# A change to a kernel

A Trainium2 kernel in raw Bass. Each change is traced through the code before it is run; then its result is given, and at the end why.

## The inputs

From the reference program:

~~~python
D_MODEL = 1024
BATCH = 1
SEQ = 256
DEPTH = 2
GDN_HEADS = 4
GDN_DK = 64
GDN_DV = 64
GDN_QK_W = GDN_HEADS * GDN_DK
GDN_V_W = GDN_HEADS * GDN_DV
GDN_QKV_W = 2 * GDN_QK_W + GDN_V_W
GDN_CONV = 4
GDN_CHUNK = 64
S5_WIDTH = 256
S5_GROUP_CH = 16
S5_GROUPS = S5_WIDTH // S5_GROUP_CH
S5_STATE = 64
DIFF_HEADS = 4
DIFF_DQK = 64
DIFF_DV = 2 * DIFF_DQK
DIFF_QK_W = DIFF_HEADS * 2 * DIFF_DQK
DIFF_V_W = DIFF_HEADS * DIFF_DV
Q_BLOCK = 128
MIX_WIDTH = GDN_V_W + S5_WIDTH + DIFF_V_W
IN_SIZES = (GDN_QKV_W, GDN_V_W, GDN_HEADS, GDN_HEADS, S5_WIDTH, DIFF_QK_W, DIFF_QK_W, DIFF_V_W)
IN_WIDTH = sum(IN_SIZES)
PEER_HEADS = 8
PEER_DQ = 128
PEER_DHALF = PEER_DQ // 2
N_KEYS = 128
N_EXPERTS = N_KEYS * N_KEYS
PEER_TOPK = 16
PEER_BLOCK = 128
NORM_EPS = 1e-6
kernel_name = "hybrid_gdn_s5_diffattn_peer"
~~~

The reference program's inputs, by name, type and shape:

~~~text
x: float32 [1, 256, 1024]
norm1_g: float32 [2, 1024]
w_in: float32 [2, 1024, 2824]
gdn_conv_w: float32 [2, 4, 768]
gdn_a_log: float32 [2, 4]
gdn_dt_bias: float32 [2, 4]
gdn_norm_g: float32 [2, 64]
s5_lambda_re: float32 [2, 16, 64]
s5_lambda_im: float32 [2, 16, 64]
s5_b_re: float32 [2, 16, 64, 16]
s5_b_im: float32 [2, 16, 64, 16]
s5_c_re: float32 [2, 16, 16, 64]
s5_c_im: float32 [2, 16, 16, 64]
s5_d: float32 [2, 256]
s5_log_step: float32 [2, 16]
s5_glu_w: float32 [2, 256, 512]
s5_glu_b: float32 [2, 512]
diff_lq1: float32 [2, 64]
diff_lk1: float32 [2, 64]
diff_lq2: float32 [2, 64]
diff_lk2: float32 [2, 64]
diff_norm_g: float32 [2, 128]
w_out: float32 [2, 1024, 1024]
norm2_g: float32 [2, 1024]
peer_wq: float32 [2, 1024, 1024]
peer_keys: float32 [2, 8, 2, 128, 64]
peer_u: float32 [2, 16384, 1024]
peer_v: float32 [2, 16384, 1024]
final_g: float32 [1024]
~~~

## The kernel

This version passes the check below. Parts that the changes do not touch are left out, as marked.

~~~python
from contextlib import ExitStack
import numpy as np
import concourse.bass as bass
from concourse import mybir
P = 128
D = 1024
KT = D // P
SEQ = 256
TB = SEQ // P
DEPTH = 2
HEADS = 4
DK = 64
CONV = 4
QKV = 3 * HEADS * DK
CT = QKV // P
# ... lines 16 to 26 left out
GELU = float(np.sqrt(2.0 / np.pi))
# ... lines 28 to 38 left out
CHUNKS += [(f"{b}{n}", half) for b in "qk" for n in range(2) for half in range(2)] + [("glu", 0)]
CHUNKS += [(f"out{b}", half) for half in (1, 0) for b in range(4)]
CHUNKS += [(f"wq{b}", half) for b in range(4) for half in range(2)]
# ... lines 42 to 49 stand in the diff
FIRST_USE = {name: n for n, name in enumerate(FIRST_LOADS)}
NI = DEPTH * TB
NP = NI * PH // 2
PAIR = 2 * TOPK
URING, VRING, WRING = 7, 11, 4
# ... lines 55 to 63 left out
U_GROWS = PAIR * LAST_BLOCK + 8
V_GROWS = PAIR * LAST_BLOCK - 16
# ... lines 66 to 71 stand in the diff
    at, out = 0, {}
    for name, n in pairs:
# ... lines 74 to 84 left out
LEVELS = 7
# ... lines 86 to 89 left out
def ring_loads():
    last, count, loads = {}, [0] * WRING, {}
# ... lines 92 to 98 left out
RING_LOADS = ring_loads()
class Signal:
    def __init__(self, sem, per, base):
        self.sem, self.per, self.base = sem, per, base
# ... lines 103 to 124 left out
def _build(nc, ctx, x, w_blocks, cols_d, rows_d, keys_d, u_tab, v_tab, cst_d, fin_d, out):
    def sb(name, shape, dt=F32):
        return ctx.enter_context(nc.sbuf_tensor(name, shape, dt))[(slice(None),) * len(shape)]
    def signal(name, per=1, base=None):
        return Signal(ctx.enter_context(nc.semaphore(name)), per, per if base is None else base)
    def bc(a, shape):
        return a.broadcast_to(shape)
    h = sb("h", [P, TB, D])
    hn = sb("hn", [P, D])
    hnT = sb("hnT", [P, KT, P])
# ... lines 135 to 142 left out
    raw = sb("raw", [P, CT, P + CONV - 1])
    keyT = sb("keyT", [P, 3, 2, P])
    zbuf = sb("zbuf", [P, 256])
    zg = sb("zg", [P, 256])
    vbuf = sb("vbuf", [P, TB, 512])
    kT = sb("kT", [P, HEADS, SEQ])
    uT = sb("uT", [P, 2, P])
# ... lines 150 to 159 left out
    def col(name):
        return cols[:, COLS[name][0]:COLS[name][1]]
    def row(name):
        return rows[:, ROWS[name][0]:ROWS[name][1]]
    def const(name):
        return cst[:, CST[name][0]:CST[name][1]]
    ident, tri, negT, negq, perm = const("ident"), const("tri"), const("negT"), const("negq"), const("perm")
    zeros, two0, qmask = const("zeros"), const("two0"), const("qmask")
    zq = cst[:, CST["zeros"][0]:CST["negq"][1]]
    lev = const("lev").rearrange("p (l i) -> p l i", l=LEVELS)
    iota = const("iota")
    ones = cst[0:1, CST["tri"][0]:CST["tri"][1]]
    def heads4(a):
        return a.rearrange("p (h i) -> p h i", h=HEADS)
    places = [gd[:, 512 * i:512 * i + 512] for i in range(8)]
    LT, QK, XM, ML0, ML1, TIT, dec, TI = (heads4(m) for m in places)
    ltqk = gd[:, 0:1024].rearrange("p (k h i) -> p k h i", k=2, h=HEADS)
    MLs = (ML0, ML1)
    convm = gd[:, 0:3072].rearrange("p (n i) -> p n i", n=CT * CONV)
    gbc = TI
    nat = raw.rearrange("p c t -> p (c t)")[:, 0:QKV]
# ... lines 181 to 183 left out
    convd = keyT[:, :, :, :].rearrange("p k g t -> p (k g) t")
# ... lines 185 to 211 left out
    (stp, xr, th, zz, em1, kk_, s2, c2, t0, t1, t2, sin1, cosm1, are, aim, kre, kim, mag) = (tiny(8) for _ in range(18))
# ... lines 213 to 215 left out
    ab = tiny(8)
    tail = tiny(3 * CT).rearrange("p (c t) -> p c t", c=CT)
    beta, hbeta, gg, ga, gb_, ea, ngc, eg = (tiny(4) for _ in range(8))
    qkn, gss, dss = tiny(8), tiny(4), tiny(4)
    nlam, lsum = tiny(1), tiny(2)
# ... lines 221 to 239 left out
    jk = tiny(64)
    ps = ctx.enter_context(nc.psum_tensor("ps", [P, 8, 512], F32))
# ... lines 242 to 258 left out
    rstd_ready = signal("rstd_ready", 1, 1)
# ... lines 260 to 269 stand in the diff
    sines_ready = signal("sines_ready")
    tables_ready = signal("tables_ready")
    lam_sum = signal("lam_sum")
    lam_exp = signal("lam_exp")
    a_pre = signal("a_pre")
    a_ln = signal("a_ln")
    g_ready = signal("g_ready")
    gbc_ready = signal("gbc_ready")
    gcum_done = signal("gcum_done")
    ngc_ready = signal("ngc_ready")
    dec_ready = signal("dec_ready")
# ... lines 281 to 283 left out
    y_done = signal("y_done", 4)
    y_ready = signal("y_ready", 4, 0)
    y_arg = signal("y_arg")
    y_tanh = signal("y_tanh")
    yT_ready = signal("yT_ready")
    glu_tanh = signal("glu_tanh")
    glu_out = signal("glu_out")
    conv_done = signal("conv_done", 2)
    conv_tanh = signal("conv_tanh", 2)
    silu_ready = signal("silu_ready", 2)
    z_tanh = signal("z_tanh")
    nat_done = signal("nat_done", 1, 2)
    nat_ss = signal("nat_ss")
    qk_ready = signal("qk_ready")
# ... lines 298 to 321 left out
    att_exp = signal("att_exp")
    att_rz = signal("att_rz")
    att_p1 = signal("att_p1")
    pd_ready = signal("pd_ready")
    pT_done = signal("pT_done")
    pT_ready = signal("pT_ready")
# ... lines 328 to 340 left out
    cols_in, rows_in, c_in, keys_in, lev_in = (signal(f"{n}_in") for n in ("cols", "rows", "c", "keys", "lev"))
# ... lines 342 to 345 left out
    bu0_read = signal("bu0_read")
    yc_ready = signal("yc_ready")
# ... lines 348 to 403 left out
    probs0 = uring[:, 0, :].rearrange("p (h m k) -> p h m k", h=HEADS, m=2)
    pT0 = uring[:, 1, 0:512].rearrange("p (g q) -> p g q", g=4)
    aos0 = uring[:, 1, 512:1024]
    s5y0 = uring[:, 2, 0:256].rearrange("p (c t) -> p c t", c=2)
    s5w0 = uring[:, 2, 256:512].rearrange("p (c t) -> p c t", c=2)
# ... lines 409 to 415 left out
    warm = gd[:, 0:512]
# ... lines 417 to 487 left out
        for half in range(2):
# ... lines 489 to 493 left out
    def _(pe):
        def mm(o, a, b, start=True):
            return nc.tensor.matmul(o, a, b, start=start, stop=True, skip_group_check=True)
        def turn(o, a):
            return nc.tensor.transpose(o, a, ident)
# ... lines 499 to 503 left out
        def chunk_in(i, name, half):
# ... lines 505 to 509 left out
            slot, count, _ = RING_LOADS[i, c]
# ... lines 511 to 540 left out
        def y_part(i, j):
# ... lines 542 to 550 left out
            ins.then_inc(y_done.sem, 1)
# ... lines 552 to 561 left out
        def turn_probs(i, r, h0, nh, o):
            pr = probs(i % 2)
            pe.wait_ge(pd_ready.sem, r + 1)
            for g in range(4):
                src = pr[:, g, 0, :] if i % 2 == 0 else pr[:, h0 + g // 2, 0, (g % 2) * P:(g % 2 + 1) * P]
                ins = turn(o[:, g * P:(g + 1) * P], src)
# ... lines 568 to 579 stand in the diff
                    ins.then_inc(chunk_done.sem, 1)
                return ins
            def rows_fill(name, half, o, ks, fresh, last=True):
                tile, landed, value = first_slot(name, half)
                pe.wait_ge(landed.sem, value)
                for k in ks:
                    ins = mm(o, hnT[:, 4 * half + k, :], tile[:, k, :], fresh and k == ks[0])
                if last:
                    ins.then_inc(chunk_done.sem, 1)
                return ins
            def bu_of(*groups):
                for m in range(2):
                    for c, name in enumerate(("bre", "bim")):
                        for j, o in groups:
                            r = slice(32 * j, 32 * j + 32)
                            ins = mm(o[:, (2 * m + c) * P:(2 * m + c + 1) * P],
                                     col(name).rearrange("p (c n) -> p c n", c=2)[r, m, :], uT[r, m, :])
                            if (m, c) == (1, 1):
                                ins.then_inc(bu_done.sem, 1)
            def y_of(*groups):
                pe.wait_ge(*s5_ready(0, groups[-1] + 1))
                for m in range(2):
                    for r in range(2):
                        for j in groups:
                            ins = mm(B[2][32 * j:32 * j + 32, m * P:(m + 1) * P], cz[:, 2 * r, j + 4 * m, :],
                                     s5b[1 + j % 2][:, m, r, :], r == 0)
                            if (m, r) == (1, 1):
                                ins.then_inc(y_done.sem, 1)
            def products(lv):
                a, b, _ = turns_of(lv)
                ML = ML1 if lv == 1 else later_masks[lv - 2]
                for g, o in enumerate((a, b)):
                    if lv == 1 and g == 0:
                        pe.wait_ge(ml_ready.sem, 1)
                        pe.wait_ge(ti_ready.sem, 1)
                    elif lv > 1 and g == 0:
                        pe.wait_ge(later_mask.sem, lv - 1)
                        pe.wait_ge(inv_ready.sem, 2 * lv - 3)
                    elif lv > 1:
                        pe.wait_ge(inv_ready.sem, 2 * lv - 2)
                    for hd in (2 * g, 2 * g + 1):
                        ins = mm(B[o][:, hd * P:(hd + 1) * P], ML[:, hd, :], TI[:, hd, :])
                    ins.then_inc(x_done.sem, 1)
            def updates(lv):
                a, b, c = turns_of(lv)
                if lv > 1:
                    pe.wait_ge(tit_ready.sem, lv - 1)
                if lv < LEVELS - 1:
                    for g, o in enumerate((c, a)):
                        pe.wait_ge(xm_ready.sem, 2 * lv - 1 + g)
                        for hd in (2 * g, 2 * g + 1):
                            ins = mm(B[o][:, hd * P:(hd + 1) * P], TIT[:, hd, :], XM[:, hd, :])
                        ins.then_inc(ti_done.sem, 1)
                else:
                    pe.wait_ge(xm_ready.sem, 2 * lv)
                for hd in range(HEADS):
                    ins = mm(B[b][:, hd * P:(hd + 1) * P], XM[:, hd, :], TIT[:, hd, :])
                ins.then_inc(tit_done.sem, 1)
# ... lines 638 to 648 left out
                ins.then_inc(s0_done.sem, 1)
# ... lines 650 to 711 stand in the diff
                g = hd // 2
                o = B[5] if hd % 2 else B[4]
# ... lines 714 to 748 stand in the diff
            mm(B[7], ident, bc(negq[:, None, :], [P, HEADS, P]))
            for hd in range(HEADS):
                for m in range(2):
# ... lines 752 to 762 stand in the diff
            tile, landed, value = first_slot("glu", 0)
            pe.wait_ge(landed.sem, value)
# ... lines 765 to 780 stand in the diff
            pe.wait_ge(tit_ready.sem, LEVELS - 1)
# ... lines 782 to 788 stand in the diff
                ins = mm(B[c][:, hd * DK:(hd + 1) * DK], QK[:, hd, :], unew[:, hd * DK:(hd + 1) * DK])
# ... lines 790 to 794 left out
            for b in range(1, 4):
# ... lines 796 to 808 stand in the diff
            for k in range(4):
# ... lines 810 to 816 stand in the diff
            for k in range(4):
                ins = mm(B[5 - k // 2][:, k % 2 * P:(k % 2 + 1) * P], hn[:, (4 + k) * P:(5 + k) * P], perm)
# ... lines 819 to 825 stand in the diff
            cols_fill("wq0", 1, B[1][:, 0:128], True, (1,), True, h2T)
# ... lines 827 to 841 left out
        def mix(i):
            t, layer = i % 2, i // 2
# ... lines 844 to 851 left out
            pe.wait_ge(*trT_ready(i, 1))
            fill(i, "u", 0, M2, True)
            yield place(i, 39)
            pe.wait_ge(*trT_ready(i, 2))
            fill(i, "u", 1, M2, True)
            if layer > 0:
                pe.wait_ge(*params_in(layer, 64))
            for k in range(KT):
                ins = mm(M2[:, 256:264], hnT[:, k, :], col("wab").rearrange("p (k c) -> p k c", k=KT)[:, k, :], k == 0)
            ins.then_inc(u_done.sem, 1)
            for c in range(4):
                yield place(i, 40 + c)
                fill(i, f"qkv{c // 2}", c % 2, M0[:, 256 * (c // 2):256 * (c // 2) + 256], c == 0)
                if c == 1:
                    yield place(i, 41.5)
                    pe.wait_ge(*fill_act(i, 1))
# ... lines 868 to 877 left out
            pe.wait_ge(*gbc_ready(i, 1))
            pe.wait_ge(*fill_act(i, 2))
# ... lines 880 to 883 left out
            ins.then_inc(gcum_done.sem, 1)
# ... lines 885 to 889 left out
            pe.wait_ge(*convm_ready(i, 1))
            pe.wait_ge(*ngc_ready(i, 1))
# ... lines 892 to 1064 left out
        def attention(i):
# ... lines 1066 to 1081 left out
            if t == 1:
                yield place(i, 73.2 if wide else 71.3)
                pe.wait_ge(att_exp.sem, rs[0] + 1)
                scores_of(i, rs[1], *round_heads(i, rs[1]))
                yield place(i, 75.9 if wide else 74.3)
                pe.wait_ge(att_exp.sem, rs[1] + 1)
# ... lines 1088 to 1092 left out
            pe.wait_ge(pT_ready.sem, rs[-1] + 1)
# ... lines 1094 to 1103 left out
        def values(m, i):
            first_, fresh = 32 * m + 4 * i, m % 4 == 0 and i == 0
# ... lines 1106 to 1144 left out
    def _(dve):
        V = nc.vector
        fence = V.drain
        def add_y(b):
# ... lines 1149 to 1164 stand in the diff
            fence()
            V.tensor_scalar(xr, xr, -80.0, 80.0, ALU.max, ALU.min)
# ... lines 1167 to 1195 left out
            dve.wait_ge(sines_ready.sem, layer + 1)
# ... lines 1197 to 1218 left out
            V.tensor_tensor(kim, kim, t1, ALU.subtract)
            fence()
            V.tensor_tensor(kre, kre, t2, ALU.mult)
# ... lines 1222 to 1231 stand in the diff
                pc, psn = pw[0] if n in (1, 4, 16, 64) else pw[1]
# ... lines 1233 to 1268 left out
        def ssm(i, j):
# ... lines 1270 to 1282 left out
            if j > 0:
                dve.wait_ge(*y_done(i, j))
# ... lines 1285 to 1324 left out
        def heads64(a):
            return a.rearrange("p (h d) -> p h d", d=DK)
# ... lines 1327 to 1446 left out
                V.scalar_tensor_tensor(s5y[:, half, :], uT[:, half, :], col("dsk")[:, half:half + 1], s5y[:, half, :],
                                       ALU.mult, ALU.add)
# ... lines 1449 to 1501 left out
        def silu(i, lo, hi, o):
            dve.wait_ge(*conv_tanh(i, 1 if lo == 0 else 2))
            c = convd[:, lo:hi, :]
            V.scalar_tensor_tensor(c, c, 1.0, o[:, 0:(hi - lo) * P].rearrange("p (c t) -> p c t", t=P), ALU.add,
                                   ALU.mult).then_inc(silu_ready.sem, 1)
# ... lines 1507 to 1656 left out
        def first_mixer():
            B = [bank(n) for n in range(8)]
            made = tables(0)
            def step():
                next(made, None)
            def ssm_of(j):
# ... lines 1663 to 1668 left out
                V.tensor_tensor(Z, bub, ph_s, ALU.mult).then_inc(bu0_read.sem, 1)
                fence()
                if j >= 2:
                    dve.wait_ge(*y_done(0, j - 1))
# ... lines 1673 to 1690 left out
            def later(lv):
                V.tensor_tensor(later_masks[lv - 2], LT, bc(lev[:, lv:lv + 1, :], [P, HEADS, P]), ALU.mult
                                ).then_inc(later_mask.sem, 1)
            def inverse(lv):
                a, _, c = turns_of(lv)
                for g, o in enumerate((c, a)):
                    dve.wait_ge(ti_done.sem, 1 + 2 * lv - 1 + g)
                    hs = slice(2 * g, 2 * g + 2)
                    V.tensor_tensor(TI[:, hs, :], TI[:, hs, :], heads4(B[o])[:, hs, :], ALU.add
                                    ).then_inc(inv_ready.sem, 1)
            def inverse_turned(lv):
                dve.wait_ge(tit_done.sem, lv)
                V.tensor_tensor(TIT, TIT, heads4(B[turns_of(lv)[1]]), ALU.add).then_inc(tit_ready.sem, 1)
# ... lines 1704 to 1707 left out
            V.tensor_scalar(diag, ident, rstd, None, ALU.mult).then_inc(diag_ready.sem, 1)
            V.tensor_copy(perm.rearrange("p (q i c) -> p q i c", q=4, i=8),
                          ident.rearrange("p (c i q) -> p q i c", c=4, i=8))
            V.tensor_scalar(two0, bc(ident[:, 0:1], [P, P]), 2.0, None, ALU.mult)
# ... lines 1712 to 1735 stand in the diff
            V.tensor_scalar(hbeta, beta, 0.25, 0.25, ALU.mult, ALU.add)
            V.tensor_scalar(beta, beta, 0.5, 0.5, ALU.mult, ALU.add)
# ... lines 1738 to 1756 stand in the diff
                V.tensor_tensor(ltqk[:, :, r:HEADS:2, :], o.rearrange("p (k g i) -> p k g i", k=2, g=2),
                                bc(dec[:, None, r:HEADS:2, :], [P, 2, 2, P]), ALU.mult)
            fence()
            dve.wait_ge(pool_made.sem, 1)
            V.tensor_tensor(ML0, LT, bc(lev[:, 0:1, :], [P, HEADS, P]), ALU.mult)
            V.tensor_tensor(ML1, LT, bc(lev[:, 1:2, :], [P, HEADS, P]), ALU.mult).then_inc(ml_ready.sem, 1)
# ... lines 1763 to 1792 stand in the diff
            fence()
            V.scalar_tensor_tensor(heads64(zg), heads64(zg), 0.5, bc(row("gng")[:, None, :], [P, HEADS, DK]),
# ... lines 1795 to 1798 left out
            for m, o in enumerate((B[6], B[7])):
                V.tensor_reduce(mx[:, m, :], heads4(o), AX, ALU.max)
# ... lines 1801 to 1821 stand in the diff
            V.tensor_scalar(lrz, rz[:, 1, :], nlam, None, ALU.mult)
# ... lines 1823 to 1839 stand in the diff
            V.scalar_tensor_tensor(heads4(hn[:, 512:1024]), heads4(aos0), row("lamrest"),
                                   bc(row("dng")[:, None, :], [P, HEADS, P]), ALU.mult, ALU.mult
# ... lines 1842 to 1862 left out
            V.reciprocal(rstd, rstd).then_inc(rstd_ready.sem, 1)
# ... lines 1864 to 1901 left out
    def _(act):
        S = nc.scalar
        def copy(dst, src, scale=1.0):
            return S.activation(dst, src, ACT.Copy, scale=scale)
        def turned(i, n, o, hn_tiles):
# ... lines 1907 to 1919 left out
            S.activation(stp, col("lst"), ACT.Exp).then_inc(step_ready.sem, 1)
# ... lines 1921 to 2131 left out
        def attention(i):
# ... lines 2133 to 2136 left out
            S.activation(s5w, s5w, ACT.Tanh, scale=GELU).then_inc(y_tanh.sem, 1)
            yield place(i, 67.3)
            act.wait_ge(*chunk_done(i, AT["glu", 0] + 1))
            S.activation(gtmp, M2[:, 256:512], ACT.Tanh, scale=0.25).then_inc(glu_tanh.sem, 1)
# ... lines 2141 to 2159 left out
            S.activation(dss, dss, ACT.Sqrt, scale=1.0 / DV2, bias=eps).then_inc(ao_ss.sem, 1)
# ... lines 2161 to 2169 left out
        def final_second():
# ... lines 2171 to 2177 left out
            S.activation(rstd, ss, ACT.Sqrt, bias=bias0).then_inc(final_ss.sem, 1)
# ... lines 2179 to 2182 left out
        def first_mixer():
            B = [bank(n) for n in range(8)]
            def used(name, half):
                act.wait_ge(*chunk_done(0, FIRST_USE[name, half] + 1))
            def products_copy(lv):
                a, b, _ = turns_of(lv)
                for g, o in enumerate((a, b)):
                    act.wait_ge(x_done.sem, 2 * lv - 1 + g)
                    hs = slice(2 * g, 2 * g + 2)
                    copy(XM[:, hs, :], heads4(B[o])[:, hs, :]).then_inc(xm_ready.sem, 1)
            def exps(m):
                for hd in range(HEADS):
                    S.activation(probs0[:, hd, m, :], B[6 + m][:, hd * P:(hd + 1) * P], ACT.Exp,
                                 bias=mx[:, m, hd:hd + 1], scale=DK ** -0.5, accum_out=zsum[:, m, hd:hd + 1])
            def part_copy(n, ks, o):
                act.wait_ge(tr_done.sem, 2 + n)
                copy(hnT[:, ks, :], o.rearrange("p (k t) -> p k t", t=P)).then_inc(trT_ready.sem, 1)
# ... lines 2200 to 2202 left out
            S.activation(junk0, h[:, 0, :], ACT.Square, scale=1.0 / 32.0, accum_out=ss)
# ... lines 2204 to 2243 stand in the diff
            S.activation(ea, row("alog"), ACT.Exp)
# ... lines 2245 to 2277 stand in the diff
            used("q1", 1)
            copy(qT[:, :, :], heads4(B[6])).then_inc(fill_act.sem, 1)
            products_copy(2)
# ... lines 2281 to 2293 stand in the diff
            act.wait_ge(att_rz.sem, 1)
# ... lines 2295 to 2305 stand in the diff
            S.activation(dss, dss, ACT.Sqrt, scale=1.0 / DV2, bias=eps).then_inc(ao_ss.sem, 1)
# ... lines 2307 to 2315 left out
            S.activation(gss, gss, ACT.Sqrt, scale=1.0 / DK, bias=eps).then_inc(og_ss.sem, 1)
# ... lines 2317 to 2327 left out
            copy(h2T[0], B[4].rearrange("p (k t) -> p k t", k=4)).then_inc(trT_ready.sem, 1)
# ... lines 2329 to 2332 left out
            S.activation(rstd, ss, ACT.Sqrt, bias=bias0).then_inc(sd_ready.sem, 1)
            act.wait_ge(tr_done.sem, 8)
            copy(h2T[1][:, 2:4, :], B[4][:, 0:256].rearrange("p (k t) -> p k t", k=2)).then_inc(trT_ready.sem, 1)
# ... lines 2336 to 2356 left out
        for n in range(NP):
# ... lines 2358 to 2360 left out
            for j in range(PAIR):
                if j == 24 and n % 4 != 3:
                    softmax(n + 1)
                if j == PAIR - 1:
                    act.wait_ge(gelu_arg.sem, n + 1)
                    S.activation(gt, gt, ACT.Tanh, scale=GELU).then_inc(gelu_tanh.sem, 1)
# ... lines 2367 to 2371 left out
    def _(pool):
# ... lines 2373 to 2375 left out
        def u_gather(q):
            tile, landed, _ = u_place(q)
# ... lines 2378 to 2391 left out
        def v_gather(q):
            tile, landed, _ = v_place(q)
# ... lines 2394 to 2492 left out
~~~

## The check

Each version is built for the chip and then run in the instruction-level simulator with its race detector on. The run must end, and the outputs must be finite and agree with the reference within bounds. A version can fail by a data race, a semaphore race, a deadlock, NaN or inf, wrong values, a read of memory that it has not written, or a refusal by the build. The simulator fills memory that was never written with NaN and refuses most reads of bytes that still belong to an earlier tile. The race detector takes semaphore waits and drains, with what follows from them, as order. Queue order serves between TensorE's matmuls and transposes, except in the row-tile case below; on another engine it does not order a compute instruction's write after an earlier compute instruction's read, whatever the distance. It also counts as data races, when nothing orders them, two engines on one PSUM bank and 32-partition quadrant, reads included; two matmuls from different row tiles of one tiling mode into one bank and quadrant; and two Pool instructions in which different Q7 cores both read or both write the same 16 partitions, the cores being counted from each operand's start partition. A wait on an engine's compute instruction covers its earlier compute instructions. Most reads of SBUF or PSUM bytes last written under another tensor's name are refused, padding included.

## Change 1, to the kernel above

~~~diff
--- before.py
+++ after.py
@@ -42,8 +42,8 @@
 NC = len(CHUNKS)
 AT = {name: n for n, name in enumerate(CHUNKS)}
 FIRST_LOADS = [("qkv0", 0), ("qkv1", 0), ("qkv0", 1), ("qkv1", 1), ("qkv2", 0), ("qkv2", 1), ("u", 0), ("u", 1),
-               ("z", 0), ("z", 1), ("v0", 0), ("v0", 1), ("v1", 0), ("v1", 1), ("q0", 0), ("q0", 1), ("q1", 0),
-               ("q1", 1), ("k0", 0), ("k0", 1), ("k1", 0), ("k1", 1), ("glu", 0)]
+               ("z", 0), ("z", 1), ("q0", 0), ("q0", 1), ("q1", 0), ("q1", 1), ("k0", 0), ("k0", 1), ("k1", 0),
+               ("k1", 1), ("v0", 0), ("v0", 1), ("v1", 0), ("v1", 1), ("glu", 0)]
 FIRST_LOADS += [(f"out{b}", half) for half in (1, 0) for b in range(4)]
 FIRST_LOADS += [(f"wq{b}", half) for b in range(4) for half in range(2)]
 FIRST_AT = {name: n for n, name in enumerate(FIRST_LOADS)}
@@ -66,6 +66,7 @@
 V_GROUPS = 5
 V_LEAD = 3
 WARM = 2
+WARM_SHORT = 5
 FIRST_GATES = 5
 KEEP = 2
 def fields(*pairs):
@@ -260,10 +261,10 @@
     hn1_ready = signal("hn1_ready", 1, 0)
     hn2_ready = signal("hn2_ready")
     tr_done = signal("tr_done", 6, 8)
-    trT_ready = signal("trT_ready", 6, 6)
+    trT_ready = signal("trT_ready", 6, 9)
     chunk_done = signal("chunk_done", NC)
     u_done = signal("u_done", 1, 1)
-    fill_act = signal("fill_act", 6, 7)
+    fill_act = signal("fill_act", 6, 8)
     convm_ready = signal("convm_ready", 1, 1)
     step_ready = signal("step_ready")
     half_angle = signal("half_angle")
@@ -568,12 +569,14 @@
             ins.then_inc(pT_done.sem, 1)
         def first_mixer():
             B = [bank(n) for n in range(8)]
-            def cols_fill(name, half, o, fresh, js=(0, 1), last=True, turned=None):
+            def cols_fill(name, half, o, fresh, js=(0, 1), last=True, turned=None, piecewise=False):
                 tile, landed, value = first_slot(name, half)
                 pe.wait_ge(landed.sem, value)
                 src = hnT[:, 4 * half:4 * half + 4, :] if turned is None else turned[half]
                 for j in js:
                     for k in range(4):
+                        if piecewise and j == js[0]:
+                            pe.wait_ge(trT_ready.sem, k + 1)
                         ins = mm(o[:, (j - js[0]) * P:(j - js[0] + 1) * P], tile[:, k, j * P:(j + 1) * P],
                                  src[:, k, :], fresh and half == 0 and j == js[0] and k == 0)
                 if last:
@@ -650,62 +653,59 @@
             pe.wait_ge(eps_ready.sem, 1)
             for _ in range(WARM):
                 mm(B[7], warm[:, 0:P], warm)
+            for _ in range(WARM_SHORT):
+                mm(B[7][:, 0:P], warm[:, 0:P], warm[:, 0:P])
             pe.wait_ge(x_in[0].sem, 16)
             pe.wait_ge(diag_ready.sem, 1)
             for half in range(2):
                 for k in range(4):
                     ins = mm(B[half][:, k * P:(k + 1) * P], h[:, 0, (4 * half + k) * P:(4 * half + k + 1) * P], diag)
                 ins.then_inc(tr_done.sem, 1)
-            pe.wait_ge(trT_ready.sem, 1)
-            cols_fill("qkv0", 0, B[4][:, 0:256], True)
+            cols_fill("qkv0", 0, B[4][:, 0:256], True, piecewise=True)
             cols_fill("qkv1", 0, B[4][:, 256:512], False)
             pe.wait_ge(turned_dve.sem, 1)
             cols_fill("qkv0", 1, B[4][:, 0:256], False)
             cols_fill("qkv1", 1, B[4][:, 256:512], False)
+            for k in range(KT):
+                ins = mm(B[2][:, 256:264], hnT[:, k, :], col("wab").rearrange("p (k c) -> p k c", k=KT)[:, k, :], k == 0)
+            ins.then_inc(u_done.sem, 1)
             cols_fill("qkv2", 0, B[5][:, 0:256], True)
             cols_fill("qkv2", 1, B[5][:, 0:256], False)
             pe.wait_ge(convm_ready.sem, 1)
-            pe.wait_ge(fill_act.sem, 1)
+            pe.wait_ge(fill_act.sem, 2)
             conv(0, 0, 4, B[6])
-            pe.wait_ge(fill_act.sem, 2)
+            pe.wait_ge(fill_act.sem, 3)
             conv(0, 4, 6, B[7])
-            cols_fill("u", 0, B[2][:, 0:256], True)
-            cols_fill("u", 1, B[2][:, 0:256], False)
-            for k in range(KT):
-                ins = mm(B[2][:, 256:264], hnT[:, k, :], col("wab").rearrange("p (k c) -> p k c", k=KT)[:, k, :], k == 0)
-            ins.then_inc(u_done.sem, 1)
             pe.wait_ge(cst_in.sem, 16)
             pe.wait_ge(*silu_ready(0, 1))
             for j in range(4):
                 ins = turn(B[4][:, j * P:(j + 1) * P], convd[:, j, :])
             ins.then_inc(nat_done.sem, 1)
+            mm(B[1], ident, bc(negT[:, None, :], [P, HEADS, P]))
+            pe.wait_ge(*gbc_ready(0, 1))
+            mm(B[3][:, 264:268], tri, gg)
+            for hd in range(HEADS):
+                ins = mm(B[1][:, hd * P:(hd + 1) * P], gbc[:, hd, :], tri, False)
+            ins.then_inc(gcum_done.sem, 1)
             pe.wait_ge(*silu_ready(0, 2))
             for j in range(2):
                 ins = turn(B[5][:, j * P:(j + 1) * P], convd[:, 4 + j, :])
             ins.then_inc(nat_done.sem, 1)
+            cols_fill("u", 0, B[2][:, 0:256], True)
+            cols_fill("u", 1, B[2][:, 0:256], False)
+            pe.wait_ge(*ngc_ready(0, 1))
             rows_fill("z", 0, B[3][:, 0:256], range(4), True)
-            rows_fill("z", 1, B[3][:, 0:256], range(4), False)
-            pe.wait_ge(fill_act.sem, 3)
-            bu_of((0, B[0]))
-            mm(B[1], ident, bc(negT[:, None, :], [P, HEADS, P]))
-            rows_fill("v0", 0, B[7][:, 0:256], range(4), True)
-            rows_fill("v0", 1, B[7][:, 0:256], (0, 1), False, False)
-            pe.wait_ge(*gbc_ready(0, 1))
-            mm(B[2][:, 264:268], tri, gg)
-            for hd in range(HEADS):
-                ins = mm(B[1][:, hd * P:(hd + 1) * P], gbc[:, hd, :], tri, False)
-            ins.then_inc(gcum_done.sem, 1)
-            rows_fill("v0", 1, B[7][:, 0:256], (2, 3), False)
             pe.wait_ge(*qk_ready(0, 1))
             for n in range(4):
                 ins = turn(B[4][:, n * P:(n + 1) * P], nat[:, n * P:(n + 1) * P])
             ins.then_inc(keyT_done.sem, 1)
-            rows_fill("v1", 0, B[7][:, 256:512], range(4), False)
+            rows_fill("z", 1, B[3][:, 0:256], range(4), False)
             pe.wait_ge(*kb_ready(0, 1))
             for g in range(2):
                 ins = turn(B[5][:, g * P:(g + 1) * P], kb[:, g * P:(g + 1) * P])
             ins.then_inc(keyT_done.sem, 1)
-            rows_fill("v1", 1, B[7][:, 256:512], range(4), False)
+            pe.wait_ge(fill_act.sem, 4)
+            bu_of((0, B[0]))
             pe.wait_ge(keyT_ready.sem, 2)
             for hd in range(HEADS):
                 r = slice(64 * (hd % 2), 64 * (hd % 2) + 64)
@@ -714,35 +714,32 @@
                 mm(o[:, g * P:(g + 1) * P], keyT[r, 1, g, :], keyT[r, 2, g, :])
                 ins = mm(o[:, 256 + g * P:256 + (g + 1) * P], keyT[r, 1, g, :], keyT[r, 0, g, :])
             ins.then_inc(kk_done.sem, 1)
-            pe.wait_ge(*dec_ready(0, 1))
-            pe.wait_ge(bu0_read.sem, 1)
-            bu_of((1, B[1]), (2, B[0]))
             cols_fill("q0", 0, B[6][:, 0:256], True)
+            cols_fill("q0", 1, B[6][:, 0:256], False)
             pe.wait_ge(*lt_ready(0, 1))
             for hd in range(HEADS):
                 ins = turn(B[4][:, hd * P:(hd + 1) * P], TIT[:, hd, :])
             ins.then_inc(ti_done.sem, 1)
-            cols_fill("q0", 1, B[6][:, 0:256], False)
-            pe.wait_ge(fill_act.sem, 4)
+            cols_fill("q1", 0, B[6][:, 256:512], False)
+            pe.wait_ge(fill_act.sem, 5)
             products(1)
-            cols_fill("q1", 0, B[6][:, 256:512], False)
+            cols_fill("q1", 1, B[6][:, 256:512], False)
             updates(1)
+            pe.wait_ge(*dec_ready(0, 1))
+            pe.wait_ge(bu0_read.sem, 1)
+            bu_of((1, B[1]), (2, B[0]))
+            cols_fill("k0", 0, B[7][:, 0:256], True)
+            products(2)
+            cols_fill("k0", 1, B[7][:, 0:256], False)
+            updates(2)
+            cols_fill("k1", 0, B[7][:, 256:512], False)
             pe.wait_ge(tables_ready.sem, 1)
-            pe.wait_ge(*ngc_ready(0, 1))
             y_of(0)
+            products(3)
+            cols_fill("k1", 1, B[7][:, 256:512], False)
+            updates(3)
             pe.wait_ge(bu0_read.sem, 2)
             bu_of((3, B[1]))
-            cols_fill("q1", 1, B[6][:, 256:512], False)
-            products(2)
-            pe.wait_ge(fill_act.sem, 5)
-            cols_fill("k0", 0, B[7][:, 0:256], True)
-            updates(2)
-            y_of(1)
-            cols_fill("k0", 1, B[7][:, 0:256], False)
-            products(3)
-            cols_fill("k1", 0, B[7][:, 256:512], False)
-            updates(3)
-            cols_fill("k1", 1, B[7][:, 256:512], False)
             pe.wait_ge(fill_act.sem, 6)
             mm(B[6], ident, bc(negq[:, None, :], [P, HEADS, P]))
             pe.wait_ge(fill_act.sem, 7)
@@ -752,11 +749,23 @@
                     ins = mm(B[6 + m][:, hd * P:(hd + 1) * P], qT[64 * m:64 * m + 64, hd, :],
                              kT[64 * m:64 * m + 64, hd, 0:P], False)
             ins.then_inc(att_done.sem, 1)
-            y_of(2, 3)
+            y_of(1)
             products(4)
             updates(4)
+            pe.wait_ge(att_exp.sem, 1)
+            rows_fill("v0", 0, B[7][:, 0:256], range(4), True)
             products(5)
+            rows_fill("v0", 1, B[7][:, 0:256], range(4), False)
             updates(5)
+            rows_fill("v1", 0, B[7][:, 256:512], range(4), False)
+            y_of(2, 3)
+            products(6)
+            rows_fill("v1", 1, B[7][:, 256:512], range(4), False)
+            updates(6)
+            pe.wait_ge(pd_ready.sem, 1)
+            for hd in range(HEADS):
+                ins = turn(B[0][:, hd * P:(hd + 1) * P], probs0[:, hd, 0, :])
+            ins.then_inc(pT_done.sem, 1)
             pe.wait_ge(cst_ready.sem, 1)
             pe.wait_ge(*yT_ready(0, 1))
             mm(B[2], two0, row("glb"))
@@ -765,16 +774,11 @@
             for k in range(2):
                 ins = mm(B[2], s5w0[:, k, :], tile[:, 2 * k:2 * k + 2, :].rearrange("p k c -> p (k c)"), False)
             ins.then_inc(chunk_done.sem, 1)
-            pe.wait_ge(pd_ready.sem, 1)
-            for hd in range(HEADS):
-                ins = turn(B[0][:, hd * P:(hd + 1) * P], probs0[:, hd, 0, :])
-            ins.then_inc(pT_done.sem, 1)
-            products(6)
+            pe.wait_ge(fill_act.sem, 8)
             pe.wait_ge(pT_ready.sem, 1)
             for hd in range(HEADS):
                 ins = mm(B[1][:, hd * P:(hd + 1) * P], pT0[:, hd, :], vbuf[:, 0, hd * P:(hd + 1) * P])
             ins.then_inc(ao_done.sem, 1)
-            updates(6)
             pe.wait_ge(*glu_out(0, 1))
             part((2, 3), B[2][:, 0:256])
             a, b_, c = turns_of(7)
@@ -782,7 +786,7 @@
             for hd in range(HEADS):
                 ins = mm(B[a][:, hd * DK:(hd + 1) * DK], TIT[:, hd, :], nat[:, 512 + hd * DK:512 + (hd + 1) * DK])
             ins.then_inc(solve_done.sem, 1)
-            pe.wait_ge(trT_ready.sem, 2)
+            pe.wait_ge(trT_ready.sem, 5)
             rows_fill("out0", 0, out_block(0), (2, 3), True, False)
             pe.wait_ge(*unew_ready(0, 1))
             for hd in range(HEADS):
@@ -796,13 +800,13 @@
                 rows_fill(f"out{b}", 0, out_block(b), (2, 3), b == 2, False)
             pe.wait_ge(ahn_ready.sem, 1)
             part((4, 5, 6, 7), B[0])
-            pe.wait_ge(trT_ready.sem, 3)
+            pe.wait_ge(trT_ready.sem, 6)
             for b in range(3):
                 rows_fill(f"out{b}", 1, out_block(b), range(4), False)
             pe.wait_ge(*mix_ready(0, 1))
             part((0, 1), B[2][:, 256:512])
             rows_fill("out3", 1, out_block(3), range(4), False)
-            pe.wait_ge(trT_ready.sem, 4)
+            pe.wait_ge(trT_ready.sem, 7)
             for b in range(3):
                 rows_fill(f"out{b}", 0, out_block(b), (0, 1), False)
             pe.wait_ge(hg_ready.sem, 1)
@@ -810,7 +814,7 @@
                 ins = mm(B[4][:, k * P:(k + 1) * P], hn[:, k * P:(k + 1) * P], perm)
             ins.then_inc(tr_done.sem, 1)
             rows_fill("out3", 0, out_block(3), (0, 1), False)
-            pe.wait_ge(trT_ready.sem, 5)
+            pe.wait_ge(trT_ready.sem, 8)
             cols_fill("wq0", 0, B[6][:, 0:128], True, (0,), False, h2T)
             cols_fill("wq0", 0, B[1][:, 0:128], True, (1,), True, h2T)
             pe.wait_ge(hg_ready.sem, 2)
@@ -819,7 +823,7 @@
                 if k % 2:
                     ins.then_inc(tr_done.sem, 1)
             pe.wait_ge(turned_dve.sem, 2)
-            pe.wait_ge(trT_ready.sem, 6)
+            pe.wait_ge(trT_ready.sem, 9)
             cols_fill("wq0", 1, B[6][:, 0:128], True, (0,), False, h2T).then_inc(q0_done.sem, 1)
             pe.wait_ge(rstd_ready.sem, 1)
             mm(B[7][:, 256:257], perm, rstd).then_inc(turned_rstd.sem, 1)
@@ -1149,16 +1153,21 @@
             t = b % 2
             dve.wait_ge(v_used.sem, 32 * (b + 1))
             V.tensor_tensor(h[:, t, :], h[:, t, :], yp, ALU.add).then_inc(y_read.sem, 1)
+        def lam_sums():
+            V.tensor_tensor_reduce(jk, row("lq1"), row("lk1"), 1.0, 0.0, ALU.mult, ALU.add, lsum[:, 0:1])
+            fence()
+            V.tensor_tensor_reduce(jk, row("lq2"), row("lk2"), 1.0, 0.0, ALU.mult, ALU.add, lsum[:, 1:2])
+            V.drain().then_inc(lam_sum.sem, 1)
+        def lam_value(layer):
+            dve.wait_ge(lam_exp.sem, layer + 1)
+            V.tensor_tensor(nlam, lsum[:, 1:2], lsum[:, 0:1], ALU.subtract)
+            fence()
+            V.tensor_tensor(nlam, nlam, row("laminit"), ALU.subtract)
         def tables(i):
             layer = i // 2
-            if layer == 0:
-                dve.wait_ge(rows_in.sem, 16)
-            else:
+            if layer > 0:
                 dve.wait_ge(*params_in(layer, 64))
-            V.tensor_tensor_reduce(jk, row("lq1"), row("lk1"), 1.0, 0.0, ALU.mult, ALU.add, lsum[:, 0:1])
-            fence()
-            V.tensor_tensor_reduce(jk, row("lq2"), row("lk2"), 1.0, 0.0, ALU.mult, ALU.add, lsum[:, 1:2])
-            V.drain().then_inc(lam_sum.sem, 1)
+                lam_sums()
             dve.wait_ge(step_ready.sem, layer + 1)
             V.tensor_tensor(xr, col("lre"), stp, ALU.mult)
             V.tensor_tensor(th, col("lim"), stp, ALU.mult)
@@ -1222,10 +1231,10 @@
             V.tensor_tensor(kim, kim, t2, ALU.mult)
             V.memset(phase_c[:, :, 0:1], 1.0)
             V.memset(phase_s[:, :, 0:1], 0.0)
-            dve.wait_ge(lam_exp.sem, layer + 1)
-            V.tensor_tensor(nlam, lsum[:, 1:2], lsum[:, 0:1], ALU.subtract)
-            fence()
-            V.tensor_tensor(nlam, nlam, row("laminit"), ALU.subtract)
+            if layer > 0:
+                lam_value(layer)
+            else:
+                fence()
             n = 1
             while n < P:
                 yield 12 + 2 * n.bit_length()
@@ -1712,24 +1721,23 @@
             V.tensor_reduce(qmask, ident.rearrange("p (q s) -> p q s", q=4), AX, ALU.add)
             V.drain().then_inc(cst_ready.sem, 1)
             dve.wait_ge(cols_in.sem, 16)
+            step()
             dve.wait_ge(tr_done.sem, 2)
             for k in range(4, 8):
                 ins = V.tensor_scalar(hnT[:, k, :], B[1][:, (k - 4) * P:(k - 3) * P], col("g1")[:, k:k + 1], None,
                                       ALU.mult)
             ins.then_inc(turned_dve.sem, 1)
-            for _ in range(6):
-                step()
-            silu(0, 0, 4, B[6])
-            step()
-            silu(0, 4, 6, B[7])
             step()
             step()
-            dve.wait_ge(fill_act.sem, 3)
+            dve.wait_ge(rows_in.sem, 16)
+            lam_sums()
+            dve.wait_ge(fill_act.sem, 1)
             V.tensor_tensor(ga, ab[:, 0:4], row("dt"), ALU.add)
             fence()
             V.scalar_tensor_tensor(gb_, ga, -1.0, ga, ALU.mult, ALU.max)
             V.tensor_scalar(ga, ga, 0.0, None, ALU.max)
             V.drain().then_inc(a_pre.sem, 1)
+            step()
             step()
             dve.wait_ge(*a_ln(0, 1))
             V.tensor_tensor(ga, ga, gb_, ALU.add)
@@ -1738,19 +1746,22 @@
             fence()
             V.scalar_tensor_tensor(gg, ga, -1.0, ea, ALU.mult, ALU.mult)
             V.drain().then_inc(g_ready.sem, 1)
+            lam_value(0)
+            step()
+            step()
+            silu(0, 0, 4, B[6])
+            silu(0, 4, 6, B[7])
+            step()
+            dve.wait_ge(*gcum_done(0, 1))
+            V.tensor_scalar(ngc, B[3][:, 264:268], -1.0, None, ALU.mult)
+            V.drain().then_inc(ngc_ready.sem, 1)
             step()
             dve.wait_ge(*nat_ss(0, 1))
             V.reciprocal(qkn, qkn)
             fence()
             V.tensor_tensor(heads64(nat[:, 0:512]), heads64(B[4]), bc(qkn[:, :, None], [P, 8, DK]), ALU.mult)
             V.drain().then_inc(qk_ready.sem, 1)
-            dve.wait_ge(*gcum_done(0, 1))
-            V.tensor_scalar(ngc, B[2][:, 264:268], -1.0, None, ALU.mult)
-            V.drain().then_inc(ngc_ready.sem, 1)
             step()
-            opening = ssm_of(0)
-            next(opening)
-            next(opening)
             dve.wait_ge(*kk_done(0, 1))
             dve.wait_ge(*dec_ready(0, 1))
             for r, o in enumerate((B[4], B[5])):
@@ -1763,30 +1774,29 @@
             fence()
             V.tensor_tensor(TIT, bc(ident[:, None, :], [P, HEADS, P]), ML0, ALU.add)
             V.drain().then_inc(lt_ready.sem, 1)
+            step()
+            step()
+            opening = ssm_of(0)
+            next(opening)
+            later(2)
+            next(opening)
+            inverse(1)
+            inverse_turned(1)
             for _ in opening:
                 pass
+            later(3)
             step()
             second = ssm_of(1)
             next(second)
-            later(2)
-            inverse(1)
-            inverse_turned(1)
+            inverse(2)
+            inverse_turned(2)
             for _ in second:
                 pass
+            later(4)
             third = ssm_of(2)
             next(third)
-            later(3)
-            inverse(2)
-            inverse_turned(2)
-            for _ in third:
-                pass
-            last = ssm_of(3)
-            next(last)
-            later(4)
             inverse(3)
             inverse_turned(3)
-            for _ in last:
-                pass
             later(5)
             dve.wait_ge(*z_tanh(0, 1))
             V.scalar_tensor_tensor(zg, zg, 1.0, zbuf, ALU.add, ALU.mult)
@@ -1801,21 +1811,13 @@
             fence()
             V.tensor_scalar(mx, mx, -(DK ** -0.5), None, ALU.mult)
             V.drain().then_inc(att_max.sem, 1)
-            dve.wait_ge(yc_ready.sem, 1)
-            for half in range(2):
-                V.scalar_tensor_tensor(s5y0[:, half, :], uT[:, half, :], col("dsk")[:, half:half + 1], s5y0[:, half, :],
-                                       ALU.mult, ALU.add)
-            fence()
-            V.scalar_tensor_tensor(s5w0, s5y0, 0.044715, s5y0, ALU.mult, ALU.mult)
-            fence()
-            V.scalar_tensor_tensor(s5w0, s5w0, 1.0, s5y0, ALU.add, ALU.mult)
-            V.drain().then_inc(y_arg.sem, 1)
-            later(6)
+            for _ in third:
+                pass
             inverse(4)
             inverse_turned(4)
-            dve.wait_ge(*y_tanh(0, 1))
-            V.scalar_tensor_tensor(s5w0, s5w0, 1.0, s5y0, ALU.add, ALU.mult)
-            V.drain().then_inc(yT_ready.sem, 1)
+            last = ssm_of(3)
+            next(last)
+            later(6)
             dve.wait_ge(att_exp.sem, 1)
             V.reciprocal(rz, zsum)
             fence()
@@ -1823,17 +1825,31 @@
             V.drain().then_inc(att_rz.sem, 1)
             inverse(5)
             inverse_turned(5)
+            for _ in last:
+                pass
             dve.wait_ge(att_p1.sem, 1)
             for hd in range(HEADS):
                 V.scalar_tensor_tensor(probs0[:, hd, 0, :], probs0[:, hd, 0, :], rz[:, 0, hd:hd + 1],
                                        probs0[:, hd, 1, :], ALU.mult, ALU.add)
             V.drain().then_inc(pd_ready.sem, 1)
+            dve.wait_ge(yc_ready.sem, 1)
+            for half in range(2):
+                V.scalar_tensor_tensor(s5y0[:, half, :], uT[:, half, :], col("dsk")[:, half:half + 1], s5y0[:, half, :],
+                                       ALU.mult, ALU.add)
+            fence()
+            V.scalar_tensor_tensor(s5w0, s5y0, 0.044715, s5y0, ALU.mult, ALU.mult)
+            fence()
+            V.scalar_tensor_tensor(s5w0, s5w0, 1.0, s5y0, ALU.add, ALU.mult)
+            V.drain().then_inc(y_arg.sem, 1)
+            inverse_turned(6)
+            dve.wait_ge(*y_tanh(0, 1))
+            V.scalar_tensor_tensor(s5w0, s5w0, 1.0, s5y0, ALU.add, ALU.mult)
+            V.drain().then_inc(yT_ready.sem, 1)
             dve.wait_ge(*glu_tanh(0, 1))
             V.tensor_scalar(gtmp0, gtmp0, 0.25, 0.25, ALU.mult, ALU.add)
             fence()
             V.tensor_tensor(hn[:, 256:512], B[2][:, 0:256], gtmp0, ALU.mult)
             V.drain().then_inc(glu_out.sem, 1)
-            inverse_turned(6)
             dve.wait_ge(*ao_ss(0, 1))
             V.reciprocal(dss, dss).then_inc(dss_ready.sem, 1)
             dve.wait_ge(*ao_scaled(0, 1))
@@ -2204,40 +2220,28 @@
             S.drain()
             S.activation(rstd, ss, ACT.Sqrt, bias=eps).then_inc(sd_ready.sem, 1)
             act.wait_ge(cols_in.sem, 16)
+            S.activation(stp, col("lst"), ACT.Exp).then_inc(step_ready.sem, 1)
             act.wait_ge(tr_done.sem, 1)
             for k in range(4):
-                ins = copy(hnT[:, k, :], B[0][:, k * P:(k + 1) * P], col("g1")[:, k:k + 1])
-            ins.then_inc(trT_ready.sem, 1)
-            S.activation(stp, col("lst"), ACT.Exp).then_inc(step_ready.sem, 1)
+                copy(hnT[:, k, :], B[0][:, k * P:(k + 1) * P], col("g1")[:, k:k + 1]).then_inc(trT_ready.sem, 1)
             act.wait_ge(cst_in.sem, 16)
             copy(raw[:, :, 0:3], bc(zeros[:, None, 0:3], [P, CT, 3]))
-            for n in range(CT * CONV):
-                ins = copy(convm[:, n, :], ident, col("conv")[:, n:n + 1])
-            ins.then_inc(convm_ready.sem, 1)
-            act.wait_ge(lam_sum.sem, 1)
-            S.activation(lsum, lsum, ACT.Exp).then_inc(lam_exp.sem, 1)
+            for n in range(2 * CT):
+                copy(convm[:, n, :], ident, col("conv")[:, n:n + 1])
             act.wait_ge(half_angle.sem, 1)
             S.activation(s2, s2, ACT.Sin)
             S.activation(c2, c2, ACT.Sin)
             S.drain().then_inc(sines_ready.sem, 1)
+            for n in range(2 * CT, CT * CONV):
+                ins = copy(convm[:, n, :], ident, col("conv")[:, n:n + 1])
+            ins.then_inc(convm_ready.sem, 1)
+            act.wait_ge(u_done.sem, 1)
+            copy(ab, B[2][:, 256:264])
+            S.drain().then_inc(fill_act.sem, 1)
             used("qkv1", 1)
             copy(raw[:, 0:4, 3:3 + P], B[4].rearrange("p (c t) -> p c t", c=4)).then_inc(fill_act.sem, 1)
-            used("qkv2", 1)
-            copy(raw[:, 4:6, 3:3 + P], B[5][:, 0:256].rearrange("p (c t) -> p c t", c=2)).then_inc(fill_act.sem, 1)
-            S.drain()
-            copy(tail, raw[:, :, P:P + 3])
-            act.wait_ge(*conv_done(0, 1))
-            S.activation(convd[:, 0:4, :], B[6].rearrange("p (c t) -> p c t", c=4), ACT.Tanh,
-                         scale=0.5).then_inc(conv_tanh.sem, 1)
-            act.wait_ge(*conv_done(0, 2))
-            S.activation(convd[:, 4:6, :], B[7][:, 0:256].rearrange("p (c t) -> p c t", c=2), ACT.Tanh,
-                         scale=0.5).then_inc(conv_tanh.sem, 1)
-            act.wait_ge(lev_in.sem, 16)
-            copy(const("lev"), const("lev"), -1.0)
-            act.wait_ge(u_done.sem, 1)
-            copy(uT[:, :, :], B[2][:, 0:256].rearrange("p (c t) -> p c t", c=2))
-            copy(ab, B[2][:, 256:264])
-            S.drain().then_inc(fill_act.sem, 1)
+            act.wait_ge(lam_sum.sem, 1)
+            S.activation(lsum, lsum, ACT.Exp).then_inc(lam_exp.sem, 1)
             act.wait_ge(*a_pre(0, 1))
             S.activation(beta, ab[:, 4:8], ACT.Tanh, scale=0.5)
             S.activation(gb_, gb_, ACT.Exp, scale=-1.0)
@@ -2245,33 +2249,45 @@
             S.drain()
             S.activation(gb_, gb_, ACT.Ln, bias=1.0)
             S.drain().then_inc(a_ln.sem, 1)
+            used("qkv2", 1)
+            copy(raw[:, 4:6, 3:3 + P], B[5][:, 0:256].rearrange("p (c t) -> p c t", c=2)).then_inc(fill_act.sem, 1)
+            S.drain()
+            copy(tail, raw[:, :, P:P + 3])
+            act.wait_ge(*g_ready(0, 1))
+            copy(gbc, bc(gg[:, :, None], [P, HEADS, P])).then_inc(gbc_ready.sem, 1)
+            act.wait_ge(lev_in.sem, 16)
+            copy(const("lev"), const("lev"), -1.0)
+            act.wait_ge(*conv_done(0, 1))
+            S.activation(convd[:, 0:4, :], B[6].rearrange("p (c t) -> p c t", c=4), ACT.Tanh,
+                         scale=0.5).then_inc(conv_tanh.sem, 1)
+            act.wait_ge(*conv_done(0, 2))
+            S.activation(convd[:, 4:6, :], B[7][:, 0:256].rearrange("p (c t) -> p c t", c=2), ACT.Tanh,
+                         scale=0.5).then_inc(conv_tanh.sem, 1)
             act.wait_ge(nat_done.sem, 1)
             squares_of(qkn, B[4], 8, DK, nat)
-            act.wait_ge(*g_ready(0, 1))
-            copy(gbc, bc(gg[:, :, None], [P, HEADS, P])).then_inc(gbc_ready.sem, 1)
-            S.drain()
+            act.wait_ge(*ngc_ready(0, 1))
+            for hd in range(HEADS):
+                S.activation(dec[:, hd, :], B[1][:, hd * P:(hd + 1) * P], ACT.Exp, bias=ngc[:, hd:hd + 1])
+            S.activation(eg, ngc, ACT.Exp, scale=-1.0)
+            S.drain().then_inc(dec_ready.sem, 1)
             S.activation(qkn[:, 0:4], qkn[:, 0:4], ACT.Sqrt, scale=float(DK), bias=eps_q)
             S.activation(qkn[:, 4:8], qkn[:, 4:8], ACT.Sqrt, bias=eps_k)
             S.drain().then_inc(nat_ss.sem, 1)
             act.wait_ge(nat_done.sem, 2)
             heads(nat[:, 512:768], B[5][:, 0:256], hbeta, DK)
-            used("z", 1)
-            copy(zbuf[:, :], B[3][:, 0:256]).then_inc(fill_act.sem, 1)
             act.wait_ge(*qk_ready(0, 1))
             heads(kb, nat[:, 256:512], beta, DK)
             S.drain().then_inc(kb_ready.sem, 1)
-            act.wait_ge(*ngc_ready(0, 1))
-            for hd in range(HEADS):
-                S.activation(dec[:, hd, :], B[1][:, hd * P:(hd + 1) * P], ACT.Exp, bias=ngc[:, hd:hd + 1])
-            S.activation(eg, ngc, ACT.Exp, scale=-1.0)
-            S.drain().then_inc(dec_ready.sem, 1)
+            used("u", 1)
+            copy(uT[:, :, :], B[2][:, 0:256].rearrange("p (c t) -> p c t", c=2)).then_inc(fill_act.sem, 1)
             act.wait_ge(keyT_done.sem, 1)
             copy(keyT[:, 0:2, :, :], B[4].rearrange("p (k g t) -> p k g t", k=2, g=2)).then_inc(keyT_ready.sem, 1)
             act.wait_ge(keyT_done.sem, 2)
             copy(keyT[:, 2, :, :], B[5][:, 0:256].rearrange("p (g t) -> p g t", g=2)).then_inc(keyT_ready.sem, 1)
+            used("z", 1)
+            copy(zbuf[:, :], B[3][:, 0:256]).then_inc(fill_act.sem, 1)
+            S.drain()
             S.activation(zg[:, :], zbuf[:, :], ACT.Tanh, scale=0.5).then_inc(z_tanh.sem, 1)
-            used("v1", 1)
-            copy(vbuf[:, 0, :], B[7]).then_inc(fill_act.sem, 1)
             act.wait_ge(ti_done.sem, 1)
             copy(TI, heads4(B[4])).then_inc(ti_ready.sem, 1)
             products_copy(1)
@@ -2281,13 +2297,9 @@
             products_copy(3)
             used("k1", 1)
             copy(kT[:, :, 0:P], heads4(B[7])).then_inc(fill_act.sem, 1)
-            act.wait_ge(*y_done(0, 4))
-            copy(s5y0, B[2][:, 0:256].rearrange("p (c t) -> p c t", c=2)).then_inc(yc_ready.sem, 1)
             products_copy(4)
             act.wait_ge(att_max.sem, 1)
             exps(0)
-            act.wait_ge(*y_arg(0, 1))
-            S.activation(s5w0, s5w0, ACT.Tanh, scale=GELU).then_inc(y_tanh.sem, 1)
             exps(1)
             S.drain().then_inc(att_exp.sem, 1)
             products_copy(5)
@@ -2295,11 +2307,17 @@
             for hd in range(HEADS):
                 copy(probs0[:, hd, 1, :], probs0[:, hd, 1, :], lrz[:, hd:hd + 1])
             S.drain().then_inc(att_p1.sem, 1)
+            act.wait_ge(*y_done(0, 4))
+            copy(s5y0, B[2][:, 0:256].rearrange("p (c t) -> p c t", c=2)).then_inc(yc_ready.sem, 1)
+            products_copy(6)
+            used("v1", 1)
+            copy(vbuf[:, 0, :], B[7]).then_inc(fill_act.sem, 1)
+            act.wait_ge(pT_done.sem, 1)
+            copy(pT0, heads4(B[0])).then_inc(pT_ready.sem, 1)
+            act.wait_ge(*y_arg(0, 1))
+            S.activation(s5w0, s5w0, ACT.Tanh, scale=GELU).then_inc(y_tanh.sem, 1)
             used("glu", 0)
             S.activation(gtmp0, B[2][:, 256:512], ACT.Tanh, scale=0.25).then_inc(glu_tanh.sem, 1)
-            act.wait_ge(pT_done.sem, 1)
-            copy(pT0, heads4(B[0])).then_inc(pT_ready.sem, 1)
-            products_copy(6)
             act.wait_ge(*ao_done(0, 1))
             squares_of(dss, B[1], HEADS, P, squares0)
             S.drain()
~~~

### Trace

1. The hunks in order.
- FIRST_LOADS puts q and k before v; `glu` stays at index 22.
- WARM_SHORT adds five 128-column matmuls into B7.
- The trT_ready base becomes 9 and the fill_act base 8.
- `cols_fill` gains piecewise waits.
- PE: `wab` moves ahead of qkv2. The gate sum moves from B2 to B3[264:268]. u, z, bu, q, k, v, y_of, level 6 and the pT turns are reordered.
- DVE: `lam_sums` and `lam_value` are split out of `tables`; steps, silu, ssm stages, masks, softmax and the S5 gate are reordered.
- ACT: stp moves forward, convm is split 12/12 around the sines, and ab, a_ln, gbc, dec, uT, zbuf, vbuf, s5y0 and pT0 move.

2. Do the chunk counts match? PE runs qkv0/0, qkv1/0, qkv0/1, qkv1/1, qkv2/0, qkv2/1, u, z, q0, q1, k0, k1, v0, v1, glu. That is FIRST_LOADS entry by entry, so `used("q1", 1)`, `used("k1", 1)` and `used("v1", 1)` each wait for the right count. The placement in `first_slot` and the loader are left out.

3. trT_ready: four ACT copies give 1 to 4, three `part_copy` calls give 5, 6 and 7, and h2T[0] and h2T[1] give 8 and 9. PE waits for 1..4 piecewise, then 5, 6, 7, 8, 9. The base of 9 agrees.

4. fill_act in ACT order: ab 1, raw 0:4 2, raw 4:6 3, uT 4, zbuf 5, qT 6, kT 7, vbuf 8. PE waits 2 and 3 before the convs, 4 before `bu_of`, 5 before `products(1)`, 6 and 7 before the scores, 8 before the value product. DVE waits 1 for ab. All fit.

5. B2: may the u fill meet ACT's `copy(ab, B[2][:, 256:264])`? That read ends at fill_act 1 and PE has passed `pe.wait_ge(fill_act.sem, 2)` before u. The u fill's start flag clears bits only, and ab has been taken. `y_of(0)` writes B2 after fill_act 4, the uT read.

6. B3: DVE reads `B[3][:, 264:268]` after gcum_done. PE's next write there is z, behind `pe.wait_ge(*ngc_ready(0, 1))`. The operand gg is settled through g_ready and gbc_ready. zbuf's read of B3 is over at fill_act 5; the banks of `turns_of` are left out, but this is the same event that the old value 4 named.

7. B1 and B0. The negT product into B1 follows turned_dve. `bu_of((1, B[1]), (2, B[0]))` waits for dec_ready and bu0_read 1, and group 3 into B1 waits for bu0_read 2. Row tiles 0/2 in B0 and 1/3 in B1 are thus separated by real waits. The pT turns into B0 wait for pd_ready, which DVE gives after finishing third and last.

8. B7: silu_ready 2 precedes k. kT is taken at fill_act 7, and the scores follow. DVE's maxima lead to att_max, ACT's `exps(1)` to att_exp, and PE waits att_exp 1 before v0. B6 follows the same chain without the v fill.

9. Overlays. `nat` is `raw`: ACT's `tail` read precedes its conv tanh, and conv_tanh, silu_ready, nat_done leads back to ACT before `squares_of` writes nat. keyT over convd follows keyT_done, after both turns. convm over warm follows tr_done 1. `part_copy` rewrites hnT only after the v fills, since its tr_done comes later on PE.

10. Drains on ACT. The drain after gbc is gone, and qkn is read by Sqrt after the squares. Between them stands `S.drain().then_inc(dec_ready.sem, 1)`, which settles it. zbuf to zg has its own new drain, and ab's drain carries fill_act 1.

11. rows_in moves out of layer 0's table start. Readers: `lam_sums` and `row("dt")` follow the new wait, ACT's `row("alog")` follows a_pre, and PE's glb follows yT_ready. In `tables` an `else: fence()` keeps a drain after the memsets. nlam gets a fence between its two writes and later drains before lrz.

12. The start as a possible cycle: ACT now reaches fill_act 1 only after half_angle, and DVE waits for fill_act 1 after three steps, not six. If half_angle came in step 4, both would stop for ever. The yields before `sines_ready` are left out. Both versions call step 13 times, 12 before the opening; eight yields are in the n loop, leaving few before it. The printed lines show no failure, but they do not exclude one.

13. Early chain otherwise: `lam_sums` gives lam_sum before ACT wants it; a_pre, a_ln, g_ready and gbc run in turn. ACT gives conv_tanh 1 and 2 before waiting for nat_done; DVE runs both silus before gcum_done, and PE's gcum needs only silu 1 and gbc. ngc_ready, dec_ready, nat_ss, qk_ready and kb_ready then follow without a loop back.

14. Levels, first. `opening` needs bu_done 1, issued before kk. `later(2)` gives mask 1. The opening's Z, which gives bu0_read 1, is issued in the first `next(opening)`, before `inverse(1)`, so `inverse(1)` cannot block it.

15. Middle: `products(3)` needs mask 2 from `later(3)` and inv_ready 3 and 4 from `inverse(2)`. PE's `y_of(0)` before it needs the opening finished and tables_ready, both of which DVE can reach without level 3. third waits y_done 1, already issued. `products(4)` needs mask 3 and inv_ready 5, and `later(4)` and `inverse(3)` precede att_max.

16. Last: PE's att_exp wait needs only products 4, att_max and exps. last waits y_done 2 from `y_of(1)`, which is earlier. `y_of(2, 3)` needs last finished, and DVE finishes it after level 5, before att_p1. `products(6)` takes mask 5 and inv_ready 9 and 10. `updates(6)` takes xm_ready 12 and tit_ready 5; ACT's preceding wait on y_done 4 is met by PE before `products(6)`.

17. The tail: pd_ready precedes DVE's yc_ready wait. ACT copies vbuf, then pT0, then takes y_arg, which DVE has given before `inverse_turned(6)`. y_tanh, yT_ready, glb, glu, glu_tanh and glu_out follow. s5b[1] and s5b[2] are rewritten only after y_done 1 and 2.

18. Mask storage and the ssm buffers are left out; in the printed code, moving `later(2)` and `later(6)` forward shows no collision.

19. Weighing: no fault is found in the printed lines. The riskiest new access is ab's read in B2 ahead of the u fill, closed by `pe.wait_ge(fill_act.sem, 2)`. The main remaining risk is the half_angle step count, which would be a deadlock, followed by unseen overlays. The forecast is a pass.

Verdict before the run: it passes the check (chance of passing: 75 in 100).

### Result

The version passed the check. It also gave the right result on a Trainium2 chip.

## Why change 1 passed

A near version failed with a data race:

~~~text
PsumBankConflict: PSUM bank conflict (core 0): DVE READ(ps) and the earlier PE WRITE(ps) both use PSUM bank 2, partitions 0-31, and nothing orders them: the earlier instruction is PE instruction #116 and engine DVE is only synchronized with PE instructions through #105.
Prior Instruction I-518 :  PE Matmult wait:S[f_in3]>=16 out=[dt.float32@ps_set+1024:[[4096, 128], [1, 128]]] in=[dt.float32@hnT_set+512:[[1024, 128], [1, 128]], dt.float32@vring_set+3072:[[11264, 128], [1, 128]]] start_tensor_calc=False stop_tensor_calc=True tile_size=(128, 128) tile_position=(0, 0) 
[cut]
~~~

From that version to this one:

~~~diff
--- before.py
+++ after.py
@@ -684,5 +684,5 @@
             mm(B[1], ident, bc(negT[:, None, :], [P, HEADS, P]))
             pe.wait_ge(*gbc_ready(0, 1))
-            mm(B[2][:, 264:268], tri, gg)
+            mm(B[3][:, 264:268], tri, gg)
             for hd in range(HEADS):
                 ins = mm(B[1][:, hd * P:(hd + 1) * P], gbc[:, hd, :], tri, False)
@@ -694,4 +694,5 @@
             cols_fill("u", 0, B[2][:, 0:256], True)
             cols_fill("u", 1, B[2][:, 0:256], False)
+            pe.wait_ge(*ngc_ready(0, 1))
             rows_fill("z", 0, B[3][:, 0:256], range(4), True)
             pe.wait_ge(*qk_ready(0, 1))
@@ -734,5 +735,4 @@
             cols_fill("k1", 0, B[7][:, 256:512], False)
             pe.wait_ge(tables_ready.sem, 1)
-            pe.wait_ge(*ngc_ready(0, 1))
             y_of(0)
             products(3)
@@ -1754,5 +1754,5 @@
             step()
             dve.wait_ge(*gcum_done(0, 1))
-            V.tensor_scalar(ngc, B[2][:, 264:268], -1.0, None, ALU.mult)
+            V.tensor_scalar(ngc, B[3][:, 264:268], -1.0, None, ALU.mult)
             V.drain().then_inc(ngc_ready.sem, 1)
             step()
@@ -2287,4 +2287,5 @@
             used("z", 1)
             copy(zbuf[:, :], B[3][:, 0:256]).then_inc(fill_act.sem, 1)
+            S.drain()
             S.activation(zg[:, :], zbuf[:, :], ACT.Tanh, scale=0.5).then_inc(z_tanh.sem, 1)
             act.wait_ge(ti_done.sem, 1)
~~~

The easiest place to break is the gate sum `tri, gg`, now issued before the u fill. It lands in `B[3][:, 264:268]`, which DVE reads into `ngc`. PE's next write to bank 3 is the z fill, and `pe.wait_ge(*ngc_ready(0, 1))` stands before it. DVE raises ngc_ready on a drain after that read. The u fill goes to bank 2, which ACT's `ab` copy left by fill_act 1.

The near version kept the sum in `B[2][:, 264:268]` and waited for ngc_ready only before `y_of(0)`. Both u fills into bank 2 could run while DVE read the sum. The message fits: the matmul writes `ps_set+1024`, the start of bank 2, and reads `hnT_set+512`, the first piece of u's second half. DVE was ordered with PE only through #105, against #116. The DVE instruction is not named, but the count points to the `ngc` read: after the last gate matmul come two turns and the eight matmuls of u's first half, so if that matmul is #105, where gcum_done is raised, u's second half starts at #116. The repair also adds an `S.drain()` between `zbuf` and `zg`, which this message does not concern.

In the kernel before the change the u fill preceded the sum, and the ngc_ready wait stood before `y_of(0)`, the next bank 2 write. The deciding rule is the message's and the check's: two engines on one bank and quadrant need an order, at disjoint columns too. The Trainium skill's PSUM page reports the same collision on trn2.

The trace in hindsight. The forecast was right. Step 6 decided it: the B3 read is closed by the ngc_ready wait before z. Step 19 instead named ab's B2 read as the riskiest access.

Step 12 is false in "after three steps, not six": the old code ran nine, six plus one plus two, before its fill_act wait. Step 18 is only half right in "moving `later(2)` and `later(6)` forward": `later(6)` now comes before the rest of `last` and the S5 argument, but it follows `inverse_turned(4)`, where it used to precede `inverse(4)`.

Steps 2, 6, 12 and 18 left matters on unprinted lines: the loader, `turns_of`, the yields before `sines_ready`, and the mask and ssm buffers. The pass settles the half_angle cycle and those overlays for the simulator; the chip run gave the right result.

To carry over. When a small PSUM result is moved ahead of a large fill, find the next write to its whole bank by another engine and check that a wait on the reader stands before that write, even where the columns are disjoint.
